# A change to a kernel

A Trainium2 kernel in Tile. Each change is traced through the code before it is run; then its result is given, and at the end why.

## The inputs

From the reference program:

~~~python
D_MODEL = 1024
BATCH = 1
SEQ = 2048
DEPTH = 1
GLA_HEADS = 4
GLA_DK = 64
GLA_DV = 128
GLA_GATE_RANK = 16
GLA_GATE_TAU = 16.0
GLA_CHUNK = 64
GLA_QK = GLA_HEADS * GLA_DK
GLA_V = GLA_HEADS * GLA_DV
ATTN_HEADS = 8
ATTN_HEAD_DIM = 64
ATTN_DIM = ATTN_HEADS * ATTN_HEAD_DIM
DILATED_PAIRS = ((128, 1), (512, 4), (2048, 16))
ATTN_BLOCK = 128
MIX_WIDTH = GLA_V + ATTN_DIM
IN_SPLITS = (GLA_QK, GLA_QK, GLA_V, GLA_V, GLA_GATE_RANK, ATTN_DIM, ATTN_DIM, ATTN_DIM)
IN_WIDTH = sum(IN_SPLITS)
D_FF = 2816
CONV_WIDTH = 3
N_MOD = 6
EPS = 1e-6
kernel_name = "hybrid_gla_dilated_attn_convffn_block"
_drawn_inputs = setup_inputs
def setup_inputs(seed: int = 0) -> dict:
    key = jax.random.key(seed)
    ks = jax.random.split(key, 17)
    f32 = jnp.float32
    L = DEPTH
    def nrm(k, shape, scale):
        return jax.random.normal(k, shape, f32) * scale
    return {
        "x": nrm(ks[0], (BATCH, SEQ, D_MODEL), 1.0),
        "c": nrm(ks[1], (BATCH, D_MODEL), 1.0),
        "w_ada": nrm(ks[2], (L, D_MODEL, N_MOD * D_MODEL), 0.5 * D_MODEL ** -0.5),
        "b_ada": nrm(ks[3], (L, N_MOD * D_MODEL), 0.02),
        "norm1_g": 1.0 + nrm(ks[4], (L, D_MODEL), 0.02),
        "w_in": nrm(ks[5], (L, D_MODEL, IN_WIDTH), D_MODEL ** -0.5),
        "gla_w_gate": nrm(ks[6], (L, GLA_GATE_RANK, GLA_QK), GLA_GATE_RANK ** -0.5),
        "gla_b_gate": nrm(ks[7], (L, GLA_QK), 0.02),
        "gla_norm_g": 1.0 + nrm(ks[8], (L, GLA_DV), 0.02),
        "q_norm_g": 1.0 + nrm(ks[9], (L, ATTN_HEAD_DIM), 0.02),
        "k_norm_g": 1.0 + nrm(ks[10], (L, ATTN_HEAD_DIM), 0.02),
        "w_out": nrm(ks[11], (L, MIX_WIDTH, D_MODEL), MIX_WIDTH ** -0.5),
        "norm2_g": 1.0 + nrm(ks[12], (L, D_MODEL), 0.02),
        "w_up": nrm(ks[13], (L, D_MODEL, 2 * D_FF), D_MODEL ** -0.5),
        "conv_w": nrm(ks[14], (L, CONV_WIDTH, 2 * D_FF), CONV_WIDTH ** -0.5),
        "conv_b": nrm(ks[15], (L, 2 * D_FF), 0.02),
        "w_down": nrm(ks[16], (L, D_FF, D_MODEL), D_FF ** -0.5),
    }
def setup_inputs(seed=0):
    import zlib
    import numpy as np
    out = dict(_drawn_inputs(seed))
    spreads = {}
    factors = {'norm1_g': 8.0,
     'gla_b_gate': 8.0,
     'gla_norm_g': 8.0,
     'q_norm_g': 8.0,
     'k_norm_g': 8.0,
     'norm2_g': 8.0,
     'conv_b': 8.0}
    for name, (base, spread) in spreads.items():
        noise = np.random.default_rng([zlib.crc32(name.encode()), seed]).standard_normal(out[name].shape)
        drawn = base * np.exp(spread * noise) if base else spread * noise
        out[name] = __import__('jax').numpy.asarray(drawn.astype(out[name].dtype))
    for name, factor in factors.items():
        out[name] = (out[name] * factor).astype(out[name].dtype)
    return out
~~~

## The kernel

This version passes the check below. Parts that the changes do not touch are left out, as marked.

~~~python
import math
from contextlib import ExitStack
import numpy as np
import concourse.bass as bass
import concourse.tile as tile
from concourse import mybir
from concourse.masks import make_identity
F32 = mybir.dt.float32
F32R = mybir.dt.float32r
U32 = mybir.dt.uint32
AF = mybir.ActivationFunctionType
ALU = mybir.AluOpType
AX = mybir.AxisListType
PSUM = bass.MemoryType.PSUM
DRAM = bass.MemoryType.DRAM
P = 128
T = 512
NCH = 4
KD = 8
NF = 22
EPS = 1e-6
BIG = 1e30
GATE = 6
FIRST = (0, 1, 2, 3)
ORDER0 = "g0 g1 g2 g3 V0 q0 q1 W0 q2 q3 V1 q4 q5 q6 q7 W1".split()
ORDER = "W0 V0 q0 q1 q2 g0 q3 V1 q4 g1 q5 q6 g2 q7 g3 W1".split()
CONST_COLS = {}
TC = dict(schedule_with_timeline_sim=True)
def const_table():
# ... lines 30 to 33 left out
    def win(t, d):
        rel = np.concatenate([t[:, None] + P - t[None, :], t[:, None] - t[None, :]], 1).astype(np.float64)
        return np.where((rel >= 0) & (rel <= P), -d * rel, -BIG)
# ... lines 37 to 46 left out
    cols["x4"] = m.T
    cols["s1"] = (q1[:, None] == np.arange(4)[None, :]).astype(np.float64)
    cols["s4"] = (b4[:, None] == np.arange(4)[None, :]).astype(np.float64)
    cols["id"] = np.eye(P)
    cols["blk"] = (p[:, None] // 64 == p[None, :] // 64) / 64.0
    cols["tri"] = (p[:, None] <= p[None, :]) / 16.0
# ... lines 53 to 67 left out
def mask_table():
    p = np.arange(P) % 32
    q = np.arange(32)
    ms = []
    for s in (16, 8, 4, 2, 1):
        same = p[:, None] // (2 * s) == q[None, :] // (2 * s)
        ms.append(same & (p[:, None] % (2 * s) < s) & (q[None, :] % (2 * s) >= s))
    return np.ascontiguousarray(np.concatenate(ms, 1).astype(np.uint32))
CONSTS = const_table()
MASKS = mask_table()
def beside(a, na, b, nb):
    acc = 0.0
    done = object()
    for _ in b:
        acc += na / nb
        while acc >= 1.0:
            acc -= 1.0
            if next(a, done) is done:
                acc = -1e9
    for _ in a:
        pass
def along(a, na, b, nb):
    acc = 0.0
    done = object()
    for _ in b:
        acc += na / nb
        while acc >= 1.0:
            acc -= 1.0
            if next(a, done) is done:
                acc = -1e9
        yield
    for _ in a:
        pass
def chain(*gs):
    for g in gs:
        yield from g
class K:
    def __init__(self, tc, A, ctx):
        self.tc, self.nc, self.A, self.ctx = tc, tc.nc, A, ctx
        pool = lambda name, bufs, **kw: ctx.enter_context(tc.tile_pool(name=name, bufs=bufs, **kw))
# ... lines 108 to 116 left out
        self.at = pool("at", 1)
# ... lines 118 to 121 left out
    def cload(self, name, shape, dt=F32):
        t = self.const.tile(list(shape), dt, name=name + "_sb")
        self.nc.sync.dma_start(t, self.A[name])
        return t
    def C(self, name):
        o, n = CONST_COLS[name]
        return self.ct[:, o:o + n]
    def pa(self, name="psa"):
        return self.psa.tile([P, T], F32, name="psa")
    def pg(self):
        return self.psg.tile([P, T], F32, name="psg")
    def copy(self, out, in_):
        self.evac += 1
        if self.evac % 2:
            self.nc.scalar.copy(out, in_)
        else:
            self.nc.vector.tensor_copy(out, in_)
    def consts(self):
        nc, A = self.nc, self.A
        self.ct = self.const.tile(list(CONSTS.shape), F32, name="consts_sb")
# ... lines 142 to 145 left out
        self.halo = self.const.tile([P, 44, 2], F32, name="halo")
        self.qg = self.cload("q_norm_g", [P, 1])
        self.kg = self.cload("k_norm_g", [P, 1])
        self.qgs = self.const.tile([P, 4], F32, name="qgs")
        nc.vector.tensor_scalar(self.qgs, self.C("qsc"), self.qg[:, 0:1], -0.5, op0=ALU.mult, op1=ALU.mult)
        self.kgs = self.const.tile([P, 1], F32, name="kgs")
        nc.vector.tensor_scalar(self.kgs, self.kg, -0.5, None, op0=ALU.mult)
        self.gw = self.const.tile([17, 256], F32, name="gw")
        nc.sync.dma_start(self.gw[0:16], A["gla_w_gate"])
        nc.sync.dma_start(self.gw[16:17], A["gla_b_gate"])
        self.gB = self.const.tile([P, 4, P], F32, name="gB")
        g = A["gla_norm_g"]
        nc.sync.dma_start(self.gB, bass.AP(tensor=g.tensor, offset=g.offset, ap=[[0, P], [0, 4], [1, P]]))
        nc.vector.tensor_scalar(self.gB, self.gB, 0.5, None, op0=ALU.mult)
        self.blk = self.const.tile([P, P], F32R, name="blk")
        nc.vector.tensor_copy(self.blk, self.C("blk"))
        self.st = self.const.tile([P, 4, P], F32, name="state")
        nc.vector.memset(self.st, 0.0)
        self.sb = []
        for i in range(2):
            t = self.const.tile([P, 4, P], F32, name=f"sbd{i}")
            nc.vector.memset(t, 0.0)
            self.sb.append(t)
    def scratch(self):
        d = lambda n, s: self.dr.tile(list(s), F32, name=n)
        self.D = []
        for c in range(NCH):
            self.D.append(dict(
                gq=d(f"gq{c}", [2, P, T]), gk=d(f"gk{c}", [2, P, T]), gv=d(f"gv{c}", [T, T]), rg=d(f"rg{c}", [T, T]),
                la=d(f"la{c}", [T, 256]),
                q=d(f"q{c}", [4, P, T]), qn=d(f"qn{c}", [4, P, T]), k=d(f"k{c}", [4, P, T]), kn=d(f"kn{c}", [4, P, T]), k4=d(f"k4{c}", [4, P, T]), v=d(f"v{c}", [4, T, P]),
                y=d(f"y{c}", [8, P, T]), x1=d(f"x1{c}", [8, P, T])))
    def wslot(self, src, n=1024, spare=None):
        nc = self.nc
        raw = self.wraw.tile([P, 1088], F32, name="wraw")
        (nc.gpsimd if self.planned else nc.sync).dma_start(raw[:, :n], src)
        if spare is None:
            hi = self.whi.tile([P, 1088], F32R, name="whi")
            lo = self.wlo.tile([P, 1088], F32R, name="wlo")
        else:
            hi, lo = spare[:, 0:1024], spare[:, 1024:2048]
        nc.scalar.copy(hi[:, :n], raw[:, :n])
        nc.vector.tensor_tensor(lo[:, :n], raw[:, :n], hi[:, :n].bitcast(F32), op=ALU.subtract)
        return hi, lo
    def wblock(self, src, k, m, spare=None):
        hi, lo = self.wslot(src, k * m, spare)
        vh = hi[:, :k * m].rearrange("p (k m) -> p k m", k=k)
        vl = lo[:, :k * m].rearrange("p (k m) -> p k m", k=k)
        return [(vh[:, i], vl[:, i]) for i in range(k)]
    def plan(self):
        def proj(c):
            for o in ORDER if c else ORDER0:
# ... lines 198 to 204 left out
                else:
                    b += 4 * (o[0] == "q")
                    if c or b not in FIRST:
                        yield "w_ch", (b,), KD, P
        def down(g):
            n = min(4, NF - 4 * g)
            yield from (("w_down", (4 * g + q,), n, 1024 // n) for q in range(n))
        def ffn(c):
            for g in range(6):
                for f in range(4 * g, min(4 * g + 4, NF)):
                    yield from (("w_up", (f + NF * half,), KD, P) for half in range(2))
                if g:
                    yield from down(g - 1)
            if c == NCH - 1:
                yield from down(5)
# ... lines 220 to 228 left out
    def weights(self, name, *idx, ahead=3):
        while len(self.wready) <= self.wpos + ahead and self.wleft:
            n, i, k, m = self.wleft.pop(0)
            self.wready.append(((n, i), self.wblock(self.A[n][i], k, m)))
        key, w = self.wready[self.wpos]
        assert key == (name, idx), (key, name, idx)
        self.wready[self.wpos] = None
        self.wpos += 1
        return w
    def mm3(self, ps, ws, hs, first=True, shared=False):
        nc = self.nc
        n = len(ws)
        for k in range(n):
            (wh, wl), (hh, hl) = ws[k], hs[k]
            nc.tensor.matmul(ps, wh, hh, start=first and k == 0, stop=False, skip_group_check=shared)
            nc.tensor.matmul(ps, wh, hl, start=False, stop=False, skip_group_check=shared)
            self.lastmm = nc.tensor.matmul(ps, wl, hh, start=False, stop=k == n - 1, skip_group_check=shared)
    def ada_setup(self):
        nc, c = self.nc, self.A["c"]
        self.cond = self.const.tile([P, 1024], F32, name="cond")
        nc.sync.dma_start(self.cond, bass.AP(tensor=c.tensor, offset=c.offset, ap=[[0, P], [1, 1024]]))
        self.n1 = self.cload("norm1_g", [P, KD])
        self.n2 = self.cload("norm2_g", [P, KD])
        self.ba = self.cload("b_ada", [P, 48])
        self.ones = self.const.tile([P, P], F32, name="ones")
        nc.vector.memset(self.ones, 1.0 / 1024)
        self.eps = self.const.tile([P, 1], F32, name="eps")
        nc.vector.memset(self.eps, EPS)
        th = self.at.tile([P, 1024], F32, name="big", bufs=4)
        tanh = nc.scalar.activation(th, self.cond, AF.Tanh, scale=0.5)
        pre = nc.scalar.preload_act_table_set("natural_log_exp_and_others")
        self.tc.add_manual_dep(pre.ins, tanh.ins.name, mybir.DependencyInfo(mybir.DependencyClass.Sync, mybir.DependencyReason.DATA))
        nc.vector.scalar_tensor_tensor(self.cond, th, 1.0, self.cond, op0=ALU.add, op1=ALU.mult)
        self.mod = self.const.tile([P, 48], F32, name="mod")
        self.G1 = self.const.tile([P, KD], F32, name="G1")
        self.G2 = self.const.tile([P, KD], F32, name="G2")
    def after(self, inst):
        self.tc.add_manual_dep(inst.ins, self.gate_ins.ins.name, mybir.DependencyInfo(mybir.DependencyClass.Sync, mybir.DependencyReason.DATA))
    def ada(self, b, raws):
        nc = self.nc
        n = 1024 // len(raws)
        for i, raw in enumerate(raws):
            ld = nc.sync.dma_start(raw, self.A["w_ada"][b][:, i * n:(i + 1) * n])
        yield
        m = self.mod[:, b:b + 1]
        for i, raw in enumerate(raws):
            self.last = nc.vector.tensor_tensor_reduce(raw, raw, self.cond[:, i * n:(i + 1) * n], 0.5, m if i else 0.0, ALU.mult, ALU.add, m)
        self.ada_end(b)
    def ada_end(self, b):
        nc = self.nc
        m = self.mod[:, b:b + 1]
        nc.vector.tensor_tensor(m, m, self.ba[:, b:b + 1], op=ALU.add)
        for j, G, g in ((1, self.G1, self.n1), (4, self.G2, self.n2)):
            if b // KD == j:
                k = b % KD
                nc.vector.scalar_tensor_tensor(G[:, k:k + 1], m, 1.0, g[:, k:k + 1], op0=ALU.add, op1=ALU.mult)
    def ada_late(self):
        nc = self.nc
        parts = [(b, j) for i in (2, 4, 3, 5) for b in range(8 * i, 8 * i + KD) for j in range(2)]
        cols = lambda j: slice(j * T, (j + 1) * T)
        raws = []
        for n in range(len(parts) + 2):
            if n < len(parts):
                b, j = parts[n]
                raw = self.gp.tile([P, T], F32, name="wada", tag=("ghi", "glo")[j])
                ld = nc.gpsimd.dma_start(raw, self.A["w_ada"][b][:, cols(j)])
                if not n:
                    self.after(ld)
                raws.append(raw)
            if n >= 2:
                b, j = parts[n - 2]
                raw, m = raws[n - 2], self.mod[:, b:b + 1]
                t = nc.vector.tensor_tensor_reduce(raw, raw, self.cond[:, cols(j)], 0.5, m if j else 0.0, ALU.mult, ALU.add, m)
                self.tc.add_manual_dep(t.ins, self.lastmm.ins.name, mybir.DependencyInfo(mybir.DependencyClass.Sync, mybir.DependencyReason.DATA))
                if j:
                    self.ada_end(b)
            yield
    def load_x(self, c):
        xs = []
        for k in range(KD):
            t = self.xp.tile([P, T], F32, name="x")
            self.nc.sync.dma_start(t, self.A["xT"][c, k])
            xs.append(t)
        return xs
    def newton(self, y, v, n):
        nc = self.nc
        t = self.gp.tile([P, T], F32, name="nwt", tag="ghi")[:, :n]
        nc.vector.scalar_tensor_tensor(t, v, self.eps[:, 0:1], y, op0=ALU.add, op1=ALU.mult)
        nc.vector.tensor_tensor(t, t, y, op=ALU.mult)
        nc.vector.scalar_tensor_tensor(y, t, -3.0, y, op0=ALU.add, op1=ALU.mult)
    def norm_stats(self, src, step=False):
        acc = None
        for k in range(KD):
            acc = self.square(acc, src(k))
        return self.norm_end(acc, step)
    def square(self, acc, x, sq=None):
        nc = self.nc
        if sq is None:
            sq = self.tmp.tile([P, T], F32, name="sq", bufs=3)
        nc.scalar.activation(sq, x, AF.Square)
        if acc is None:
            acc = self.tmp.tile([P, T], F32, name="rstd", bufs=2)
            nc.vector.tensor_copy(acc, sq)
        else:
            nc.vector.tensor_tensor(acc, acc, sq, op=ALU.add)
        return acc
    def norm_end(self, acc, step=False):
        nc = self.nc
        ms = self.pa()
        nc.tensor.matmul(ms, self.ones, acc, start=True, stop=True)
        rstd = self.tmp.tile([P, T], F32, name="rstd", bufs=2)
        nc.scalar.activation(rstd, ms, AF.Ln, bias=self.eps)
        nc.scalar.activation(rstd, rstd, AF.Exp, scale=-0.5)
        if step:
            t = self.tmp.tile([P, T], F32, name="sq", bufs=3)
            nc.vector.scalar_tensor_tensor(t, ms, self.eps[:, 0:1], rstd, op0=ALU.add, op1=ALU.mult)
            nc.vector.tensor_tensor(t, t, rstd, op=ALU.mult)
            nc.vector.tensor_scalar(t, t, -3.0, -0.5, op0=ALU.add, op1=ALU.mult)
            nc.vector.tensor_tensor(rstd, rstd, t, op=ALU.mult)
        return rstd
    def norm_mod(self, src, rstd, G, sh, keep=False):
        return [self.norm_mod1(src(k), k, rstd, G, sh, keep) for k in range(KD)]
    def norm_mod1(self, x, k, rstd, G, sh, keep=False):
        nc = self.nc
        t = self.tmp.tile([P, T], F32, name="sq", bufs=3) if keep else x
        nc.vector.scalar_tensor_tensor(t, x, G[:, k:k + 1], rstd, op0=ALU.mult, op1=ALU.mult)
        hi = self.hp.tile([P, T], F32R, name="hhi")
        nc.scalar.activation(hi, t, AF.Identity, bias=sh[:, k:k + 1])
        lo = self.hp.tile([P, T], F32R, name="hlo")
        nc.vector.scalar_tensor_tensor(lo, t, sh[:, k:k + 1], hi.bitcast(F32), op0=ALU.add, op1=ALU.subtract)
        return hi, lo
    def proj(self, c, hs, hook=None, done=()):
        nc, A, D = self.nc, self.A, self.D[c]
        put_off = c == NCH - 1
        def stage(tag=None):
            if tag:
                return self.up.tile([P, T], F32, name="stg", tag=tag)
            return self.xp.tile([P, T], F32, name="stg", tag="x")
        def chan(b):
            w = self.weights("w_ch", b)
            ps = self.pg()
            self.mm3(ps, w, hs)
            return ps
        def qk(b):
            ps = done[4 + b] if 4 + b in done else chan(4 + b)
            sq = self.gp.tile([P, T], F32, name="sq", tag="ghi")
            nc.scalar.activation(sq, ps, AF.Square)
            sh, sl = (self.gp.tile([P, T], F32R, name="sqr", tag="glo") for _ in range(2))
# ... lines 377 to 380 left out
            nc.scalar.copy(raw, ps)
            ms = self.pa()
            nc.tensor.matmul(ms, self.blk, sh, start=True, stop=False)
            last = nc.tensor.matmul(ms, self.blk, sl, start=False, stop=True)
            if b == 0:
                pre = nc.scalar.preload_act_table_set("natural_log_exp_and_others")
                self.tc.add_manual_dep(pre.ins, last.ins.name, mybir.DependencyInfo(mybir.DependencyClass.Sync, mybir.DependencyReason.DATA))
# ... lines 388 to 392 left out
            o4 = self.up.tile([P, T], F32, name="o4", tag="y0")
# ... lines 394 to 397 left out
            else:
                nc.vector.tensor_copy(o4.rearrange("p (r m) -> p r m", r=4), o.rearrange("p (m r) -> p r m", r=4))
                nc.sync.dma_start(D["k4"][b % 4], o4)
                o16 = self.up.tile([P, T], F32, name="o16", tag="y1")
# ... lines 402 to 404 left out
        def glaqk(b):
            ps = done[b] if b in done else chan(b)
            s = stage()
            nc.scalar.activation(s, ps, AF.Copy, scale=0.125 if b < 2 else 1.0)
            nc.sync.dma_start(D["gq" if b < 2 else "gk"][b % 2], s)
            yield
        gl = self.at.tile([P, 4, 16], F32, name="gl", bufs=1)
        def wide(b):
            pss = [self.pg() for _ in range(4)]
            for j in range(4):
# ... lines 415 to 418 left out
                for i, s in order:
                    h, l = hs[2 * j + i]
                    tk = slice(s * P, (s + 1) * P)
                    self.mm3(pss[s], [(h[:, tk], l[:, tk])], w[i:i + 1], i == 0 and j == 0, True)
                if j < 3:
                    yield
            for s in range(4):
                off = b and put_off
                st = stage("y0" if off else None)
                if b:
                    r = stage("y1" if off else None)
                    nc.scalar.activation(st, pss[s], AF.Tanh, scale=0.5)
                    nc.scalar.copy(r, pss[s])
                    nc.vector.scalar_tensor_tensor(st, st, 1.0, r, op0=ALU.add, op1=ALU.mult)
                    nc.vector.tensor_tensor(st, st, self.gB.rearrange("p a b -> p (a b)"), op=ALU.mult)
                else:
                    nc.scalar.copy(st, pss[s])
                nc.sync.dma_start(D["rg" if b else "gv"][s * P:(s + 1) * P, :], st)
            if b == 1 and hook:
                hook()
            yield
        def av(b):
            n = 256 if b else 272
            w = self.weights(f"w_av{b}", 0) + self.weights(f"w_av{b}", 1, ahead=2)
            if b:
                pss = [self.pg() for _ in range(2)]
                for i in range(KD):
                    for s in range(4):
                        tk = slice(s * P, (s + 1) * P)
                        self.mm3(pss[s // 2][:, s % 2 * 256:s % 2 * 256 + 256], [(h[:, tk], l[:, tk]) for h, l in hs[i:i + 1]], w[i:i + 1], i == 0 and s % 2 == 0, True)
                    if i == 3:
                        yield
            v = lambda t: t.rearrange("p (s n) -> p s n", s=2)
            for s2 in range(2):
                st = stage()
                if b:
                    nc.scalar.copy(st, pss[s2])
                else:
                    for s in range(2):
                        ps = self.pg()
                        tk = slice((2 * s2 + s) * P, (2 * s2 + s + 1) * P)
                        self.mm3(ps[:, 0:272], [(h[:, tk], l[:, tk]) for h, l in hs], w)
                        nc.scalar.copy(st[:, s * 256:(s + 1) * 256], ps[:, 0:256])
                        nc.scalar.copy(gl[:, 2 * s2 + s], ps[:, 256:272])
                for e in range(2):
                    dst = D["v"][2 * b + e].rearrange("(a s p) n -> a p s n", a=2, s=2, p=P)[s2]
                    nc.sync.dma_start(dst, v(st)[:, :, e * P:(e + 1) * P])
                yield
            if b == 0:
# ... lines 468 to 475 left out
    def gate(self, c, gl):
        nc = self.nc
        pt = self.pa()
        for s in range(4):
            nc.tensor.transpose(pt[0:16, s * P:(s + 1) * P], gl[:, s], self.C("id"))
        glr = self.at.tile([P, T], F32, name="glr", tag="pt", bufs=5)
        nc.gpsimd.memset(glr[0:32], 1.0)
        nc.vector.tensor_copy(glr[0:16], pt[0:16])
        for a in range(2):
            ps = self.pa()
            for s in range(2):
                nc.tensor.matmul(ps[:, s * 256:(s + 1) * 256], glr[0:17, (2 * a + s) * P:(2 * a + s + 1) * P], self.gw, start=True, stop=True)
            t = self.at.tile([P, T], F32, name="stage", bufs=2)
            nc.scalar.activation(t, ps, AF.Abs)
# ... lines 490 to 493 left out
    def gla(self, c, a):
        nc, D = self.nc, self.D[c]
        t2 = lambda name, bufs=1: self.at.tile([P, T], F32, name=name, tag=name, bufs=bufs)
        big = lambda: self.at.tile([P, 1024], F32, name="big", bufs=4)
        tk = slice(a * 256, a * 256 + 256)
        gt = self.at.tile([P, NCH, T], F32, name="kt", bufs=2)
        gq, gk, b, acc = (gt[:, i] for i in range(4))
# ... lines 501 to 506 left out
        for t, n in ((gv, "gv"), (rg, "rg")):
            nc.sync.dma_start(t.rearrange("p (s n) -> p s n", s=2), D[n].rearrange("(a s p) n -> a p s n", a=2, s=2, p=P)[a])
        ps = self.pa()
        for h in range(2):
            for s in range(2):
                nc.tensor.matmul(ps[:, h * 256 + s * P:h * 256 + (s + 1) * P], la[:, s * 256 + h * P:s * 256 + (h + 1) * P], self.C("tri"), start=True, stop=True)
        nc.vector.tensor_copy(b, ps)
        yield
        av, a32 = (acc[:, 256 * i:256 * i + 256].rearrange("p (e n q) -> p e n q", e=2, q=32) for i in range(2))
        off = []
        def scores(kh, qh, lvl):
            for e in range(2):
                sp = self.pa()
                R = slice(64 * e, 64 * e + 64)
                m, w = {64: ([0], 64), 32: ([0, 64], 32)}.get(lvl, ([0, 32, 64, 96], 32))
                for n in range(4):
                    for j in m:
                        k0 = n * P + j
                        q0 = k0 + (w if lvl >= 32 else 0)
                        nc.tensor.matmul(sp[j:j + w, n * w:(n + 1) * w], kh[R, k0:k0 + w], qh[R, q0:q0 + w], start=True, stop=True)
                src = sp[:, 0:P].rearrange("p (n q) -> p n q", q=32)
                if lvl == 64:
# ... lines 529 to 537 left out
        def prep(s):
            n = T // (2 * s)
            bv = b.rearrange("p (n t) -> p n t", n=n)
            df = t2("pt", 5)
            dv = df.rearrange("p (n t) -> p n t", n=n)
            nc.vector.tensor_tensor(dv, bv, bv[:, :, s - 1:s].to_broadcast([P, n, 2 * s]), op=ALU.subtract)
            nc.scalar.activation(dv[:, :, 0:s], dv[:, :, 0:s], AF.Exp, scale=-1.0)
            nc.scalar.activation(dv[:, :, s:], dv[:, :, s:], AF.Exp)
            qh, kh = t2("pt", 5), t2("pt", 5)
            nc.vector.tensor_tensor(qh, gq, df, op=ALU.mult)
            nc.vector.tensor_tensor(kh, gk, df, op=ALU.mult)
            return kh, qh, s
# ... lines 550 to 557 left out
        qb = t2("pt", 5)
        nc.vector.tensor_tensor(qb, gq, eb, op=ALU.mult)
        el = t2("pt", 5)
        b4 = b.rearrange("p (n t) -> p n t", n=4)
        nc.vector.tensor_tensor(el.rearrange("p (n t) -> p n t", n=4), b4, b4[:, :, P - 1:P].to_broadcast([P, 4, P]), op=ALU.subtract)
        nc.scalar.activation(el, el, AF.Exp, scale=-1.0)
        nc.vector.tensor_tensor(el, gk, el, op=ALU.mult)
        for s in range(2):
            sb = self.sb[s]
            part = lambda t, j: t[j:j + 32].rearrange("p e (h s) q -> p e h s q", s=2)[:, :, :, s]
            full = lambda j, q: sb[j:j + 32, :, q:q + 32].rearrange("p (h e) q -> p e h q", e=2)
            for j in range(0, P, 32):
                nc.vector.tensor_copy(full(j, j), part(av, j))
            for j in (0, 64):
                nc.vector.tensor_copy(full(j, j + 32), part(a32, j))
            for e in range(2):
                nc.scalar.copy(sb[0:64, e::2, 64:P], off[e][0:64, 0:256].rearrange("p (h s q) -> p h s q", h=2, s=2)[:, :, s])
        yield
        ps = self.pa()
        for i in range(4):
            nc.tensor.transpose(ps[:, i * P:(i + 1) * P], el[:, i * P:(i + 1) * P], self.C("id"))
        ke = t2("pt", 5)
        self.copy(ke, ps)
        yield
        ss = self.at.tile([P, 2, 4], F32, name="gss", bufs=2)
        jk = t2("pt", 5)
        os = []
        for s in range(2):
            sb = self.sb[s]
            o = self.pa()
            for hd in range(4):
                h = hd // 2
                cs = slice(h * 256 + s * P, h * 256 + (s + 1) * P)
                nc.tensor.matmul(o[:, hd * P:(hd + 1) * P], qb[:, cs], self.st[:, hd], start=True, stop=False)
                nc.tensor.matmul(o[:, hd * P:(hd + 1) * P], sb[:, hd], gv[:, s * T + hd * P:s * T + (hd + 1) * P], start=False, stop=True)
            up = self.pa()
            for hd in range(4):
                h, e = hd // 2, hd % 2
                nc.tensor.matmul(up[64 * e:64 * e + 64, h * P:(h + 1) * P], ke[:, (h * 2 + s) * P + 64 * e:(h * 2 + s) * P + 64 * e + 64], gv[:, s * T + hd * P:s * T + (hd + 1) * P], start=True, stop=True)
            for hd in range(4):
                h, e = hd // 2, hd % 2
                r = slice(64 * e, 64 * e + 64)
                last = h * 256 + s * P + P - 1
                nc.vector.scalar_tensor_tensor(self.st[r, hd], self.st[r, hd], eb[r, last:last + 1], up[r, h * P:(h + 1) * P], op0=ALU.mult, op1=ALU.add)
            for hd in range(4):
                nc.scalar.activation(jk[:, hd * P:(hd + 1) * P], o[:, hd * P:(hd + 1) * P], AF.Square, accum_out=ss[:, s, hd:hd + 1])
            os.append(o)
            yield
        nc.scalar.activation(ss, ss, AF.Ln, bias=self.eps, scale=1.0 / P)
        nc.scalar.activation(ss, ss, AF.Exp, scale=-0.5)
        ys = []
        for s in range(2):
            y = t2("pt", 5)
            for hd in range(4):
                nc.vector.scalar_tensor_tensor(y[:, hd * P:(hd + 1) * P], os[s][:, hd * P:(hd + 1) * P], ss[:, s, hd:hd + 1], rg[:, s * T + hd * P:s * T + (hd + 1) * P], op0=ALU.mult, op1=ALU.mult)
            ys.append(y)
        yield
        for s in range(2):
            ps = self.pa()
            for hd in range(4):
                nc.tensor.transpose(ps[:, hd * P:(hd + 1) * P], ys[s][:, hd * P:(hd + 1) * P], self.C("id"))
            st = t2("stage", 2)
            self.copy(st, ps)
            nc.sync.dma_start(D["y"][0:4].rearrange("h p n -> p h n")[:, :, (2 * a + s) * P:(2 * a + s + 1) * P], st.rearrange("p (h n) -> p h n", h=4))
        yield
    def attn(self, c, hp):
        nc, D = self.nc, self.D
        nk = 32 * (c + 1)
        kt = self.at.tile([P, NCH, T], F32, name="kt", bufs=2)
        for i in range(c + 1):
            nc.sync.dma_start(kt[:, i], D[i]["k"][hp])
        qf = self.at.tile([P, T], F32, name="qf", tag="stage", bufs=2)
        nc.sync.dma_start(qf, D[c]["q"][hp])
        qn = self.at.tile([P, T], F32, name="qn", tag="pt", bufs=5)
        nc.sync.dma_start(qn, D[c]["qn"][hp])
        kw = self.at.tile([P, 13 * P], F32, name="kw", tag="kt", bufs=2)
        k4 = kw[:, 0:8 * P].rearrange("p (r w m) -> p r w m", r=4, w=2)
        k1 = kw[:, 8 * P:]
        for w in range(0 if c else 1, 2):
            nc.sync.dma_start(k4[:, :, w], D[c - 1 + w]["k4"][hp].rearrange("p (r m) -> p r m", r=4))
        if c:
            nc.sync.dma_start(k1[:, 0:P], D[c - 1]["kn"][hp][:, 3 * P:4 * P])
        nc.sync.dma_start(k1[:, P:], D[c]["kn"][hp])
        v1 = self.at.tile([P, 5, P], F32, name="v1", bufs=1)
        for b in range(-1 if c else 0, 4):
            src = (D[c]["v"][hp, b * P:(b + 1) * P] if b >= 0 else D[c - 1]["v"][hp, 3 * P:4 * P])
            nc.sync.dma_start(v1[:, b + 1], src)
        yield
        md = self.at.tile([P, 2, 2, 3, 4], F32, name="md", bufs=2)
        mx, dn = md[:, 0], md[:, 1]
        s16 = [self.at.tile([P, T], F32, name="s16", bufs=2) for _ in range(2)]
        sg = lambda t, r4: t.rearrange("p (j r l) -> p r j l", j=4, r=4)[:, r4]
        s1 = lambda t, b: t.rearrange("p (r l) -> p l r", r=16)[:, 8 * b:8 * b + 8]
        H = [slice(0, 64), slice(64, P)]
        def scores(q, key, z0, bias, outs, g):
            ps = [[self.pa(), self.pa()] for _ in range(2)]
            at = lambda i, hh, z: ps[i // 2][hh][:, i % 2 * 256 + z:(i % 2 + 1) * 256]
            for i in range(4):
                z = z0(i)
                for hh in range(2):
                    nc.tensor.matmul(at(i, hh, z), q[H[hh], i * P:(i + 1) * P], key(H[hh], i, z), start=True, stop=True, skip_group_check=True)
            for i in range(4):
                z = z0(i)
                for hh in range(2):
                    TTR(outs[hh][:, i, z:], at(i, hh, z), bias[:, z:], mx[:, hh, g, i:i + 1])
        TTR = lambda out, i0, i1, acc: nc.vector.tensor_tensor_reduce(out, i0, i1, 1.0, -3.0e38, ALU.add, ALU.max, acc)
        def soft(t, hh, g, i, lo, hi):
            h = 2 * hp + hh
            nc.scalar.activation(t[:, lo:hi], t[:, lo:hi], AF.Exp, bias=nm[:, hh, g, i:i + 1], scale=2.0 ** -(h + 1), accum_out=dn[:, hh, g, i:i + 1])
        nm = self.at.tile([P, 2, 3, 4], F32, name="nm", bufs=2)
        slp = self.C("slp")[:, 24 * hp:24 * hp + 24].rearrange("p (a g i) -> p a g i", a=2, g=3)
        def turn(n, b0, part, to):
            for hh in range(2):
                ps = self.pa()
                for i in range(b0, 4):
                    nc.tensor.transpose(ps[:n, i * P:(i + 1) * P], part(S[hh], i), self.C("id"))
                self.copy(to(S[hh]), ps[:n, b0 * P:].rearrange("p (r n) -> p r n", n=P))
        def exps(g, part):
            nc.vector.scalar_tensor_tensor(nm[:, :, g], mx[:, :, g], -1.0, slp[:, :, g], op0=ALU.mult, op1=ALU.mult)
            for hh in range(2):
                for i in range(4):
                    soft(*part(hh, i))
        for hh in range(2):
            R = slice(64 * hh, 64 * hh + 64)
            ps = self.pa()
            for r4 in range(4):
                for j in range(4):
                    r = 4 * j + r4
                    nc.tensor.matmul(ps[32 * j:32 * j + 32, r4 * nk:(r4 + 1) * nk], qf[R, 32 * (4 * r4 + j):32 * (4 * r4 + j) + 32], kt[R, 0:c + 1, 32 * r:32 * r + 32], start=True, stop=True, skip_group_check=True)
            for r4 in range(4):
                TTR(s16[hh][:, r4 * nk:(r4 + 1) * nk], ps[:, r4 * nk:(r4 + 1) * nk], self.C("b16")[:, P - nk:P], mx[:, hh, 0, r4:r4 + 1])
        v16 = self.at.tile([P, 16, P], F32, name="v16", tag="kt", bufs=2)
        for i in range(c + 1):
            nc.sync.dma_start(v16[32 * i:32 * i + 32], D[i]["v"][hp].rearrange("(l r) n -> l r n", r=16))
        yield
        s4 = [self.at.tile([P, 4, 256], F32, name="big", bufs=4) for _ in range(2)]
        sn = [self.at.tile([P, 4, 256], F32, name="big", bufs=4) for _ in range(2)]
        z4 = lambda i: 0 if c else P
        z1 = lambda i: 0 if (c or i) else P
        scores(qf, lambda R, r, z: k4[R, r].rearrange("p w m -> p (w m)")[:, z:], z4, self.C("b4"), s4, 1)
        exps(0, lambda hh, i: (s16[hh], hh, 0, i, i * nk, (i + 1) * nk))
        yield
        scores(qn, lambda R, b, z: k1[R, b * P + z:b * P + 256], z1, self.C("b1"), sn, 2)
        exps(1, lambda hh, i: (s4[hh][:, i], hh, 1, i, z4(i), 256))
        S = [(s16[hh], s4[hh], sn[hh]) for hh in range(2)]
        v4 = self.at.tile([P, 2, 4, P], F32, name="v4", bufs=1)
        for w in range(2 if c else 1):
            nc.sync.dma_start(v4[:, 1 - w], D[c - w]["v"][hp].rearrange("(m r) n -> m r n", r=4))
        yield
        exps(2, lambda hh, i: (sn[hh][:, i], hh, 2, i, z1(i), 256))
        mv = md.rearrange("p q h g r -> p (q h) g r")[:, :, 2]
        x4 = [P, 4, 4, 4]
        xm = self.at.tile(x4, F32, name="xm", bufs=2)
        nc.vector.tensor_tensor(xm, mv[:, :, None, :].to_broadcast(x4), self.C("s1")[:, None, :, None].to_broadcast(x4), op=ALU.mult)
        yield
        ps = self.pa()
        nc.tensor.matmul(ps[:, 0:64], self.C("x1"), xm.rearrange("p a r b -> p (a r b)"), start=True, stop=True)
        xm = self.at.tile(x4, F32, name="xm", bufs=2)
        nc.vector.tensor_tensor(xm, ps[:, 0:64].rearrange("p (a r b) -> p a r b", r=4, b=4), self.C("s4")[:, None, None, :].to_broadcast(x4), op=ALU.mult)
        nc.vector.tensor_reduce(mv, xm, AX.X, ALU.add)
        M = self.at.tile([P, 2, 4], F32, name="M", bufs=2)
        nc.vector.tensor_reduce(M, mx.rearrange("p h g r -> p h r g"), AX.X, ALU.max)
        f = self.at.tile([P, 2, 3, 4], F32, name="f", bufs=2)
        nc.vector.tensor_tensor(f, mx, M[:, :, None, :].to_broadcast([P, 2, 3, 4]), op=ALU.subtract)
        nc.vector.tensor_tensor(f, f, slp, op=ALU.mult)
        nc.scalar.activation(f, f, AF.Exp)
        nc.vector.tensor_tensor(dn, dn, f, op=ALU.mult)
        nc.vector.tensor_reduce(M, dn.rearrange("p h g r -> p h r g"), AX.X, ALU.add)
        nc.vector.reciprocal(M, M)
        nc.vector.tensor_tensor(f, f, M[:, :, None, :].to_broadcast([P, 2, 3, 4]), op=ALU.mult)
        x2 = [P, 2, 4, 4]
        xm = self.at.tile(x4, F32, name="xm", bufs=2)[:, 0:2]
        nc.vector.tensor_tensor(xm, f[:, :, 2][:, :, None, :].to_broadcast(x2), self.C("s4")[:, None, :, None].to_broadcast(x2), op=ALU.mult)
        for hh in range(2):
            for i in range(4):
                z = 0 if c else P
                nc.vector.tensor_scalar(s4[hh][:, i, z:], s4[hh][:, i, z:], f[:, hh, 1, i:i + 1], None, op0=ALU.mult)
        turn(nk, 0, lambda t, i: t[0][:, i * nk:(i + 1) * nk], lambda t: t[0][:nk].rearrange("p (r n) -> p r n", n=P))
        yield
        ps = self.pa()
        nc.tensor.matmul(ps[:, 0:32], self.C("x4"), xm.rearrange("p a b r -> p (a b r)"), start=True, stop=True)
        xm = self.at.tile(x4, F32, name="xm", bufs=2)[:, 0:2]
        nc.vector.tensor_tensor(xm, ps[:, 0:32].rearrange("p (a b r) -> p a b r", b=4, r=4), self.C("s1")[:, None, None, :].to_broadcast(x2), op=ALU.mult)
        nc.vector.tensor_reduce(f[:, :, 2], xm, AX.X, ALU.add)
        for hh in range(2):
            for i in range(4):
                z = 0 if (c or i) else P
                nc.vector.tensor_scalar(sn[hh][:, i, z:], sn[hh][:, i, z:], f[:, hh, 2, i:i + 1], None, op0=ALU.mult)
        def weigh(out, g):
            t = self.at.tile([P, T], F32, name="pt", tag="pt", bufs=5)
            v = lambda t: t.rearrange("p (r h n) -> p r h n", r=4, h=2)
            nc.vector.tensor_tensor(v(t), v(out), f[:, :, g].rearrange("p h r -> p r h")[:, :, :, None].to_broadcast([P, 4, 2, 64]), op=ALU.mult)
            return t
        cols = lambda r4, hh: slice((2 * r4 + hh) * 64, (2 * r4 + hh + 1) * 64)
        for z in (P, 0) if c else (P,):
            turn(P, 0, lambda t, i: t[1][:, i, z:z + P], lambda t: t[1][:, :, z:z + P])
        yield
        for z in (P, 0):
            b0 = 0 if (c or z) else 1
            turn(P, b0, lambda t, i: t[2][:, i, z:z + P], lambda t: t[2][:, b0:, z:z + P])
        yield
        O16 = self.pa()
        for hh in range(2):
            for r4 in range(4):
                for j in range(4):
                    nc.tensor.matmul(O16[32 * j:32 * j + 32, cols(r4, hh)], S[hh][0][:nk, r4 * P + 32 * j:r4 * P + 32 * j + 32], v16[:nk, 4 * j + r4, H[hh]], start=True, stop=True, skip_group_check=True)
        O = self.pa()
        first = [True, True]
        def add(hh, out, lhsT, rhs):
            nc.tensor.matmul(out, lhsT, rhs, start=first[hh], stop=False, skip_group_check=True)
            first[hh] = False
        for z in (P, 0) if c else (P,):
            for r4 in range(4):
                for hh in range(2):
                    add(hh, sg(O[H[hh]], r4), v4[:, z // P, r4, H[hh]], S[hh][1][:, r4, z:z + P])
        for z in (P, 0):
            for b in range(0 if (c or z) else 1, 4):
                for hh in range(2):
                    add(hh, s1(O[H[hh]], b), v1[:, b + z // P, H[hh]], S[hh][2][:, b, z:z + P])
        acc = weigh(O16, 0)
        yield
        O16 = self.pa()
        for r4 in range(4):
            nc.tensor.transpose(O16[:, r4 * P:(r4 + 1) * P], acc[:, r4 * P:(r4 + 1) * P], self.C("id"))
        st = self.at.tile([P, T], F32, name="stage", bufs=2)
        nc.scalar.copy(st.rearrange("p (l j r) -> p r j l", j=4, r=4), O16.rearrange("p (r j l) -> p r j l", r=4, j=4))
        nc.vector.tensor_tensor(st.rearrange("p (l r) -> p r l", r=16), O.rearrange("p (r l) -> p r l", r=16), st.rearrange("p (l r) -> p r l", r=16), op=ALU.add)
        nc.sync.dma_start(D[c]["y"][4 + hp], st)
        yield
    def mix(self, c):
        for a in range(2):
            yield from self.gla(c, a)
        for hp in range(4):
            yield from self.attn(c, hp)
    def outproj(self, c):
        nc, A = self.nc, self.A
        hs = []
        for k in range(KD):
            t = self.tmp.tile([P, T], F32, name="sq", bufs=3)
            nc.sync.dma_start(t, self.D[c]["y"][k])
            if c or k > 5:
                hi, lo = (self.hp.tile([P, T], F32R, name=n) for n in ("hhi", "hlo"))
            elif k == 5:
                hi, lo = (self.up.tile([P, T], F32R, name=n, tag=n) for n in ("y0", "y1"))
            else:
                hi, lo = (self.gp.tile([P, T], F32R, name=n, tag=n) for n in ("ghi", "glo"))
            nc.scalar.copy(hi, t)
            nc.vector.tensor_tensor(lo, t, hi.bitcast(F32), op=ALU.subtract)
            hs.append((hi, lo))
        x1 = self.load_x(c)
        for cb in range(KD):
            ps = self.pg()
            self.mm3(ps, self.weights("w_out", cb), hs)
            nc.vector.scalar_tensor_tensor(x1[cb], ps, self.mod[:, 16 + cb:17 + cb], x1[cb], op0=ALU.mult, op1=ALU.add)
            yield
        self.x1[c] = x1
        rstd = self.norm_stats(lambda k: x1[k], not c)
        yield from self.tail
        self.h2[c] = self.norm_mod(lambda k: x1[k], rstd, self.G2, self.mod[:, 24:32], True)
    def ffn(self, c):
        nc, A = self.nc, self.A
        x1, h2 = self.x1[c], self.h2[c]
        groups = [list(range(i, min(i + 4, NF))) for i in range(0, NF, 4)]
        pend = None
        for gi, grp in enumerate(groups + [None]):
            gs = []
            if grp is not None:
                for f in grp:
                    ys = []
                    for half in range(2):
                        b = f + NF * half
                        ps = self.pg()
                        self.mm3(ps, self.weights("w_up", b), h2)
                        y = self.up.tile([P, T], F32, name=f"y{half}")
                        nc.scalar.activation(y, ps, AF.Identity, bias=self.cb[:, b:b + 1], scale=self.cw[:, 2, b:b + 1])
                        nc.vector.scalar_tensor_tensor(y[:, 1:], ps[:, :T - 1], self.cw[:, 1, b:b + 1], y[:, 1:], op0=ALU.mult, op1=ALU.add)
                        nc.vector.scalar_tensor_tensor(y[:, 2:], ps[:, :T - 2], self.cw[:, 0, b:b + 1], y[:, 2:], op0=ALU.mult, op1=ALU.add)
                        if c > 0:
                            nc.vector.scalar_tensor_tensor(y[:, :1], self.halo[:, b, 1:2], self.cw[:, 1, b:b + 1], y[:, :1], op0=ALU.mult, op1=ALU.add)
                            nc.vector.scalar_tensor_tensor(y[:, :2], self.halo[:, b], self.cw[:, 0, b:b + 1], y[:, :2], op0=ALU.mult, op1=ALU.add)
                        if c < NCH - 1:
                            nc.scalar.copy(self.halo[:, b], ps[:, T - 2:])
                        ys.append(y)
                        yield
                    th = self.up.tile([P, T], F32, name="th", bufs=1)
                    nc.scalar.activation(th, ys[0], AF.Tanh, scale=0.5)
                    nc.vector.scalar_tensor_tensor(th, th, 1.0, ys[0], op0=ALU.add, op1=ALU.mult)
                    nc.vector.scalar_tensor_tensor(ys[1], th, 0.5, ys[1], op0=ALU.mult, op1=ALU.mult)
                    ghi = self.gp.tile([P, T], F32R, name="ghi", tag="ghi")
                    nc.scalar.copy(ghi, ys[1])
                    glo = self.gp.tile([P, T], F32R, name="glo", tag="glo")
                    nc.vector.tensor_tensor(glo, ys[1], ghi.bitcast(F32), op=ALU.subtract)
                    gs.append((ghi, glo))
            if pend is not None:
                d = self.down(c, *pend)
                if grp is None and c < NCH - 1:
                    self.tail = d
                else:
                    yield from d
            pend = (gi, gs)
    def down(self, c, gj, pgs):
        nc, A = self.nc, self.A
        n = len(pgs)
        cols = 1024 // n
        defer = c < NCH - 1
        for q in range(1024 // cols):
            w = self.weights("w_down", gj * 4 + q)
            for cc in range(cols // P):
                cb = (q * cols) // P + cc
                ps = self.pg()
                self.mm3(ps, [(wh[:, cc * P:(cc + 1) * P], wl[:, cc * P:(cc + 1) * P]) for wh, wl in w], pgs)
                if gj == 5 and defer:
                    x1 = self.up.tile([P, T], F32, name="x1", tag=f"y{cb % 2}")
                    nc.sync.dma_start(x1, self.D[c]["x1"][cb])
                else:
                    x1 = self.x1[c][cb]
                nc.vector.scalar_tensor_tensor(x1, ps, self.mod[:, 40 + cb:41 + cb], x1, op0=ALU.mult, op1=ALU.add)
                if gj == 5:
                    nc.sync.dma_start(A["outT"][c, cb], x1)
                elif gj == 4 and defer:
                    nc.sync.dma_start(self.D[c]["x1"][cb], x1)
                yield
    def run(self):
        self.ada_setup()
        self.scratch()
        self.x1, self.h2, self.tail = {}, {}, ()
        self.planned = False
        xs = self.load_x(0)
        rstd = {0: self.norm_stats(lambda k: xs[k])}
        h0, ws, done = [], {}, {b: self.pg() for b in FIRST}
        spare = self.at.tile([P, 2048], F32R, name="w0", tag="kt", bufs=2)
        ring = self.at.tile([P, 2048], F32, name="ring", tag="kt", bufs=2)
        for k in range(KD):
            big = [self.at.tile([P, 1024], F32, name="wada", tag="big", bufs=4)]
            pair = [self.gp.tile([P, T], F32, name="wada", tag=t) for t in ("ghi", "glo")] if k < 5 else [ring[:, k % 2 * 1024:k % 2 * 1024 + 1024]]
            gs = [self.ada(KD + k, big), self.ada(k, pair)]
            for g in gs:
                next(g)
            if k < len(FIRST):
                b = FIRST[k]
                ws[b] = self.wblock(self.A["w_ch"][b], KD, P, spare if k == 3 else None)
            for g in gs:
# ... lines 900 to 903 left out
        for b in FIRST:
            for k in range(KD):
                self.mm3(done[b], ws[b][k:k + 1], h0[k:k + 1], k == 0, True)
        self.consts()
        def src(c):
            def f(k):
                t = self.tmp.tile([P, T], F32, name="sq", bufs=3)
                ld = self.nc.sync.dma_start(t, self.A["xT"][c, k])
                if c == 1:
                    self.after(ld)
                return t
            return f
        self.wleft, self.wready, self.wpos = list(self.plan()), [], 0
        self.planned = True
        hs = [h0]
        def begin(c):
            hs.append(self.norm_mod(src(c), rstd[c], self.G1, self.mod[:, 0:8]))
        def proj(c):
            yield from self.proj(c, hs.pop(), (lambda: begin(c + 1)) if c < 3 else None, () if c else done)
        def stats(c):
            acc = None
            xs = [src(c)(0)]
            yield
            for k in range(KD):
                if k + 1 < KD:
                    xs.append(src(c)(k + 1))
                yield
                acc = self.square(acc, xs[k], xs[k])
            yield
            rstd[c] = self.norm_end(acc)
            yield
        def ahead(c):
            return along(stats(c), 11, proj(c - 1), 18)
# ... lines 937 to 945 left out
def pack_blocks(w, cols):
    Kk, N = w.shape
    return w.reshape(Kk // P, P, N // cols, cols).transpose(2, 1, 0, 3).reshape(N // cols, P, (Kk // P) * cols)
def pack_down(w):
    out = []
    for g in range(6):
        n = 4 if g < 5 else 2
        out.append(pack_blocks(w[g * 512:g * 512 + n * P], 1024 // n))
    return np.concatenate(out)
def pack_tok(x):
    return x.T.reshape(KD, P, NCH, T).transpose(2, 0, 1, 3)
def colv(v):
    return v.reshape(-1, P).T
# ... lines 959 to 977 left out
def kernel(**inputs):
    import concourse.bacc as _bacc
    from concourse.bass_utils import run_bass_kernel_spmd as _run
    arrs = layout(**{n: np.asarray(a) for n, a in inputs.items()})
    nc = _bacc.Bacc("TRN2", target_bir_lowering=False, num_devices=1, dynamic_dma_scratch_size=4096)
    A = {n: nc.dram_tensor(f"in_{n}_dram", a.shape, mybir.dt.from_np(a.dtype), kind="ExternalInput").ap() for n, a in arrs.items()}
    A["outT"] = nc.dram_tensor("out_0_dram", (NCH, KD, P, T), F32, kind="ExternalOutput").ap()
# ... lines 985 to 991 left out
~~~

## The check

Each version is built for the chip and then run in the instruction-level simulator with its race detector on. The run must end, and the outputs must be finite and agree with the reference within bounds. A version can fail by a data race, a semaphore race, a deadlock, NaN or inf, wrong values, a read of memory that it has not written, or a refusal by the build. The simulator fills memory that was never written with NaN and refuses most reads of bytes that still belong to an earlier tile. Tile gives a tile its slot at its first write; tiles of one tag take their slots in the order in which the code first writes them, while other ready work may be reordered; a deadlock over slots is found when the kernel is built. The race detector takes semaphore waits and drains, with what follows from them, as order. Queue order serves between TensorE's matmuls and transposes, except in the row-tile case below; on another engine it does not order a compute instruction's write after an earlier compute instruction's read, whatever the distance. It also counts as data races, when nothing orders them, two engines on one PSUM bank and 32-partition quadrant, reads included; two matmuls from different row tiles of one tiling mode into one bank and quadrant; and two Pool instructions in which different Q7 cores both read or both write the same 16 partitions, the cores being counted from each operand's start partition. A wait on an engine's compute instruction covers its earlier compute instructions. Most reads of SBUF or PSUM bytes last written under another tensor's name are refused, padding included.

## Change 1, to the kernel above

~~~diff
--- before.py
+++ after.py
@@ -670,7 +670,9 @@
             for hh in range(2):
                 ps = self.pa()
                 for i in range(b0, 4):
-                    nc.tensor.transpose(ps[:n, i * P:(i + 1) * P], part(S[hh], i), self.C("id"))
+                    for m in range(2):
+                        B = slice(64 * m, 64 * m + 64)
+                        nc.tensor.transpose(ps[:n, i * P + 64 * m:i * P + 64 * m + 64], part(S[hh], i)[B], self.C("id")[B, B])
                 self.copy(to(S[hh]), ps[:n, b0 * P:].rearrange("p (r n) -> p r n", n=P))
         def exps(g, part):
             nc.vector.scalar_tensor_tensor(nm[:, :, g], mx[:, :, g], -1.0, slp[:, :, g], op0=ALU.mult, op1=ALU.mult)
~~~

### Trace

1. The diff has one hunk, in `turn` inside `attn`. The single transpose per block `i` becomes two. For `m` in 0 and 1, `B` is partitions 0:64 or 64:128. The input is `part(S[hh], i)[B]`, the identity is `self.C("id")[B, B]`, and the output is `ps[:n, i * P + 64 * m:i * P + 64 * m + 64]`. It touches the `psa` tile `ps`, the score tiles `s16`, `s4`, `sn` and the constant table `ct`. No pool, tag or allocation is added.

2. Shapes at the first call, `turn(nk, 0, ...)` with c = 0, so nk = 32. `part` is `t[0][:, i * nk:(i + 1) * nk]`, shape [128, 32].
- i = 0, m = 0: input partitions 0:64, columns 0:32; identity [0:64, 0:64]; output `ps[:32, 0:64]`.
- i = 0, m = 1: input partitions 64:128; identity [64:128, 64:128]; output `ps[:32, 64:128]`.
- i = 1, m = 0: input columns 32:64; output `ps[:32, 128:192]`.
- i = 3, m = 1: input columns 96:128; output `ps[:32, 448:512]`.
Each output is [32, 64], the transpose of a [64, 32] input. The shapes agree.

3. Values. Is `C("id")[B, B]` an identity? `cols["id"] = np.eye(P)`, so each diagonal 64 by 64 block is one. Output column `i*128 + 64*m + k` receives input partition `64*m + k`, the column the full transpose gave it. With both writes landed, the data equal the old result.

4. Coverage before the read. `self.copy(to(S[hh]), ps[:n, b0 * P:]...)` reads columns `b0*128` to 512. For b0 = 0 the eight writes cover 0:512. For b0 = 1 (c = 0, z = 0, `turn(P, b0, ...)`), i runs 1 to 3 and six writes cover 128:512. Every byte read is written under `psa` first. On the input side, `s16[hh][:, i*nk:(i+1)*nk]` is written on all 128 partitions by `TTR` and `soft`, and `ct` is read at the columns used before; the load of `ct` is in lines left out of `consts`.

5. Legality. Inputs are fp32 SBUF, the output is fp32 PSUM, TensorE's only target. Both inputs start at partition 0 or both at 64, so a single row position fits them; the output starts at partition 0. The Trainium skill (TensorE: Matmul & The Clock Gate) states that the row of the tile position follows the start partition of the two inputs, at 0/32/64/96, and the column follows the output's start. So m = 0 runs at row 0 and m = 1 at row 64, both 64 rows deep, both at column 0. These placements are allowed.

6. Written-bits. Eight transposes share a bank on disjoint columns, with arguments of the same form as before. None is meant to add to another, and clearing bits leaves data in place, so this suspicion yields nothing.

7. Neighbours on TensorE. `pa` allocates `[P, T]` fp32, 512 × 4 = 2048 bytes per partition, exactly one bank. At c = 0 both transposes of i = 0 write partitions 0:32, quadrant 0, of that bank, at bytes 0:256 and 256:512. They are adjacent in the queue and come from different row tiles of one tiling mode. What orders them? The columns are disjoint, and no wait or `add_manual_dep` stands between the two lines. Tile gives two TensorE instructions on one bank queue order only, and queue order does not serve across row tiles. The Trainium skill (PSUM — Partial Sum Buffer) states that different row tiles cannot use one bank at the same time, that software has to synchronise them, and that such a pair in one bank and quadrant raised the collision error on the chip. This pair is a data race.

8. How does the unchanged code treat row tiles? In `attn`'s `scores`, `ps = [[self.pa(), self.pa()] for _ in range(2)]` gives each `hh` its own tile, and the `s16` loop calls `self.pa()` inside `for hh`. The old transpose used all 128 rows, a single row tile. The hunk is what puts rows 0 and 64 into one `ps`.

9. Remaining calls. For c = 3, nk = 128, and for every `turn(P, ...)`, the outputs span partitions 0:128, so the pair meets in all four quadrants. The alternation also pairs m = 1 of block i with m = 0 of block i + 1. The evacuating `self.copy` is on another engine and Tile makes it wait on the writers. Slot use in `psa` is unchanged at one tile per `hh`; pool sizes in `__init__` are left out.

10. Forecast. Shapes, values, coverage and operand placement close in steps 2 to 6, so the build should accept the kernel. The row-tile pair of step 7 is unordered on every schedule, and should be reported at the first `turn` executed, c = 0, hp = 0, between `ps[:32, 0:64]` and `ps[:32, 64:128]`. The expected first failure is a PSUM bank conflict counted as a data race.

Verdict before the run: it fails with a data race (chance of passing: 4 in 100).

### Result

The version failed with a data race.

~~~text
PsumBankConflict: PSUM bank conflict (core 0): PE WRITE(psa_4585) and the earlier PE WRITE(psa_4585) both use PSUM bank 6, partitions 0-31, and nothing orders them: the earlier instruction is PE instruction #2309 and engine PE is only synchronized with PE instructions through #2281. PSUM collision: two Tensor Engine matmuls from different row tiles (stationary operands at SBUF partitions 0 and 64, tiling mode 64x128) write the same PSUM bank quadrant (partitions 0-31 and 0-31) without ordering. The PE array runs different row tiles of one tiling mode concurrently; on trn2 this is NRT error 1004 (PSUM_COLLISION) at 4 or more fp32 columns per matmul and silently wrong sums at 1-2 columns.
Prior Instruction I-4586 :  PE Matmult out=[dt.float32@psa_4585_set:[[512, 32], [1, 64]]] in=[dt.float32@consts_sb_458_set+904:[[1420, 64], [1, 64]], dt.float32@s16_4158_set:[[512, 64], [1, 32]]] start_tensor_calc=True stop_tensor_calc=True is_transpose=True tile_size=(64, 32) tile_position=(0, 0) 
Current Instruction I-4587 :  PE Matmult out=[dt.float32@psa_4585_set+64:[[512, 32], [1, 64]]] in=[dt.float32@consts_sb_458_set+91848:[[1420, 64], [1, 64]], dt.float32@s16_4158_set+32768:[[512, 64], [1, 32]]] start_tensor_calc=True stop_tensor_calc=True is_transpose=True tile_size=(64, 32) tile_position=(64, 0) 
~~~

## Trying a fix

Step 7 found it: I-4586 and I-4587 are the m = 0 and m = 1 transposes of i = 0, with tile_position (0, 0) and (64, 0), in bank 6, partitions 0-31. The repair must give each row tile its own `psa` tile.

~~~diff
--- before.py
+++ after.py
@@ -669,10 +669,12 @@
         def turn(n, b0, part, to):
             for hh in range(2):
-                ps = self.pa()
+                ps = [self.pa() for _ in range(2)]
                 for i in range(b0, 4):
                     for m in range(2):
                         B = slice(64 * m, 64 * m + 64)
-                        nc.tensor.transpose(ps[:n, i * P + 64 * m:i * P + 64 * m + 64], part(S[hh], i)[B], self.C("id")[B, B])
-                self.copy(to(S[hh]), ps[:n, b0 * P:].rearrange("p (r n) -> p r n", n=P))
+                        nc.tensor.transpose(ps[m][:n, i * P + 64 * m:i * P + 64 * m + 64], part(S[hh], i)[B], self.C("id")[B, B])
+                for m in range(2):
+                    B = slice(64 * m, 64 * m + 64)
+                    self.copy(to(S[hh])[:, :, B], ps[m][:n, b0 * P:].rearrange("p (r n) -> p r n", n=P)[:, :, B])
         def exps(g, part):
             nc.vector.scalar_tensor_tensor(nm[:, :, g], mx[:, :, g], -1.0, slp[:, :, g], op0=ALU.mult, op1=ALU.mult)
~~~

Each bank now receives one row tile, and each copy reads only the 64-column pieces written in its tile. Both copies follow all transposes of their `hh`, so overwriting the scores in place stays safe. Two `psa` tiles are live at once where one was; `scores` already holds four, so slots should suffice. The remaining risks are the added copies, which shift the engine alternation of `self.copy`, and slot order beside the projection. Chance of passing: 90 in 100.

The patched version passed the check.

The run confirms that one `psa` tile per row tile removes the conflict, and that the order over slots and the values hold; the patched version was not run on a chip. It cures the fault and keeps both 64-row transposes. It costs one more `psa` tile and one more copy per `hh`. That slots suffice rested on `scores`, the pool's size being left out. The sentence before the patch that the repair must give each row tile its own `psa` tile is too strict: a wait between writes of different row tiles would also order them, though that was not run.

## Why change 1 failed

The rule is in the Trainium skill (PSUM — Partial Sum Buffer): different row tiles may not use one bank at the same time, and software must order them. Disjoint columns do not help. Before the change each transpose spanned all 128 rows, so the bank's writers shared one row tile and queue order served.

A chip would be harmed too (not run): the same page measured error 1004 at 4 or more fp32 columns per matmul, and these write 64.

The trace in hindsight. Step 7 decided it, and it holds. The message confirms step 2's first outputs, step 5's tile positions, acceptance by the build, and step 10's site: an `s16` input 32 columns wide means nk = 32, so c = 0; hp is not printed. Steps 4 and 9 named left-out lines in `consts` and `__init__`; the verdict did not rest on them. The patched version bears out step 3's values, since it keeps the same blocks and columns. The four-quadrant conflicts of step 9 are not run.

To carry over. When a matmul or transpose is split by input partitions, such as 0:64 and 64:128, check whether the halves write the same PSUM bank and quadrant. They are different row tiles, so disjoint columns and queue order do not separate them.
